# A change to a kernel

A Trainium2 kernel in raw Bass. Each change is traced through the code before it is run; then its result is given, and at the end why.

## The inputs

From the reference program:

~~~python
D_MODEL = 1024
BATCH = 1
SEQ = 512
DEPTH = 1
CHUNK = 64
RWKV_HEADS = 16
RWKV_HEAD_DIM = 64
RWKV_DIM = RWKV_HEADS * RWKV_HEAD_DIM
DECAY_LORA = 64
ICL_LORA = 64
GATE_LORA = 128
RWKV_COLS = 3 * RWKV_DIM + DECAY_LORA + ICL_LORA + GATE_LORA
RWKV_SPLITS = (RWKV_DIM, 2 * RWKV_DIM, 3 * RWKV_DIM, 3 * RWKV_DIM + DECAY_LORA, 3 * RWKV_DIM + DECAY_LORA + ICL_LORA)
GN_EPS = 64e-5
ATT_HQ = 16
ATT_HKV = 4
ATT_GROUP = ATT_HQ // ATT_HKV
ATT_DH = 64
WINDOW = 128
WINDOW_CHUNKS = WINDOW // CHUNK
Q_COLS = ATT_HQ * ATT_DH
KV_COLS = ATT_HKV * ATT_DH
QKV_COLS = Q_COLS + 2 * KV_COLS
N_BRANCH = 2
GATE_COLS = N_BRANCH * D_MODEL
IN_COLS = RWKV_COLS + QKV_COLS + GATE_COLS
D_FF = 2816
CONV_WIDTH = 3
RMS_EPS = 1e-6
NEG_INF = -1e30
kernel_name = 'hybrid_rwkv7_swa_sink_convffn'
_drawn_inputs = setup_inputs
def setup_inputs(seed: int = 0) -> dict:
    key = jax.random.key(seed)
    ks = jax.random.split(key, 32)
    f32 = jnp.float32
    L = DEPTH
    def nrm(k, shape, scale):
        return jax.random.normal(k, shape, f32) * scale
    return {
        'x': nrm(ks[0], (BATCH, SEQ, D_MODEL), 1.0),
        'norm1_g': 1.0 + nrm(ks[1], (L, D_MODEL), 0.05),
        'w_in': nrm(ks[2], (L, D_MODEL, IN_COLS), D_MODEL ** -0.5),
        'rwkv_mu': jax.random.uniform(ks[3], (L, RWKV_COLS), f32),
        'w0': jax.random.uniform(ks[4], (L, RWKV_DIM), f32, -6.0, 0.0),
        'w2': nrm(ks[5], (L, DECAY_LORA, RWKV_DIM), 0.1),
        'a0': nrm(ks[6], (L, RWKV_DIM), 0.5),
        'a2': nrm(ks[7], (L, ICL_LORA, RWKV_DIM), ICL_LORA ** -0.5),
        'g2': nrm(ks[8], (L, GATE_LORA, RWKV_DIM), GATE_LORA ** -0.5),
        'k_k': 0.85 + nrm(ks[9], (L, RWKV_DIM), 0.05),
        'k_a': 1.0 + nrm(ks[10], (L, RWKV_DIM), 0.05),
        'r_k': nrm(ks[11], (L, RWKV_HEADS, RWKV_HEAD_DIM), 0.1),
        'lnx_w': 1.0 + nrm(ks[12], (L, RWKV_DIM), 0.05),
        'lnx_b': nrm(ks[13], (L, RWKV_DIM), 0.02),
        'b_qkv': nrm(ks[14], (L, QKV_COLS), 0.02),
        'attn_sink': nrm(ks[15], (L, ATT_HQ), 1.0),
        'gate_b': nrm(ks[16], (L, GATE_COLS), 0.1),
        'w_proj_a': nrm(ks[17], (L, RWKV_DIM, D_MODEL), RWKV_DIM ** -0.5),
        'w_proj_b': nrm(ks[18], (L, Q_COLS, D_MODEL), Q_COLS ** -0.5),
        'w_out': nrm(ks[19], (L, D_MODEL, D_MODEL), D_MODEL ** -0.5),
        'norm2_g': 1.0 + nrm(ks[20], (L, D_MODEL), 0.05),
        'w_up': nrm(ks[21], (L, D_MODEL, 2 * D_FF), D_MODEL ** -0.5),
        'conv_w': nrm(ks[22], (L, CONV_WIDTH, 2 * D_FF), CONV_WIDTH ** -0.5),
        'conv_b': nrm(ks[23], (L, 2 * D_FF), 0.02),
        'w_down': nrm(ks[24], (L, D_FF, D_MODEL), D_FF ** -0.5),
        'normf_g': 1.0 + nrm(ks[25], (D_MODEL,), 0.05),
    }
def setup_inputs(seed=0):
    import zlib
    import numpy as np
    out = dict(_drawn_inputs(seed))
    spreads = {}
    factors = {'w2': 4.484,
     'k_k': 4.216,
     'k_a': 3.26,
     'lnx_w': 3.757,
     'lnx_b': 8.0,
     'b_qkv': 4.393,
     'attn_sink': 8.0,
     'gate_b': 4.425,
     'conv_b': 4.033}
    for name, (base, spread) in spreads.items():
        noise = np.random.default_rng([zlib.crc32(name.encode()), seed]).standard_normal(out[name].shape)
        drawn = base * np.exp(spread * noise) if base else spread * noise
        out[name] = __import__('jax').numpy.asarray(drawn.astype(out[name].dtype))
    for name, factor in factors.items():
        out[name] = (out[name] * factor).astype(out[name].dtype)
    return out
~~~

## The kernel

This version passes the check below. Parts that the changes do not touch are left out, as marked.

~~~python
from contextlib import ExitStack, contextmanager
import numpy as np
import concourse.bass as bass
from concourse import mybir
F32 = mybir.dt.float32
F32R = mybir.dt.float32r
F16 = mybir.dt.float16
U32 = mybir.dt.uint32
ALU = mybir.AluOpType
ACT = mybir.ActivationFunctionType
AX = mybir.AxisListType.X
P = 128
T = 512
D = 1024
KT = D // P
NT = T // P
C = 128
HD = 64
PAIRS = 8
DFF = 2816
FT = DFF // P
RW = 3328
QKV = 1536
AC = 64
# ... lines 25 to 28 left out
RAW, HL = 4, 2
N_AUX, N_QKV, N_RKV, N_GATE, N_PROJ, N_OUT, N_UP = 0, 2, 14, 38, 54, 70, 78
N_DOWN = N_UP + 2 * FT
N_END = N_DOWN + 3 * KT
DOWN_K = (8, 8, FT - 16)
PARAMS, N_PAR = {}, 0
# ... lines 35 to 42 left out
        self.eng, self.sem, self.base, self.k = eng, sem, 0, 0
# ... lines 44 to 55 left out
def build(nc, x, norm1_g, w_in, rwkv_mu, w0, w2, a0, a2, g2, k_k, k_a, r_k, lnx_w, lnx_b,
          b_qkv, attn_sink, gate_b, w_proj_a, w_proj_b, w_out, norm2_g, w_up, conv_w,
          conv_b, w_down, normf_g, out):
    with ExitStack() as ctx:
        def sb(name, shape, dt=F32):
            return ctx.enter_context(nc.sbuf_tensor(name, shape, dt))
        def sem(name):
            return ctx.enter_context(nc.semaphore(name))
        ident = sb("ident", [P, P])
# ... lines 65 to 74 left out
        col = {name: par[:, o:o + n] for name, (o, n) in PARAMS.items()}
# ... lines 76 to 78 left out
        eps_col = sb("eps_col", [P, 2])
# ... lines 80 to 87 left out
        stat = sb("stat", [P, 16])
# ... lines 89 to 93 left out
        K = 1024
# ... lines 95 to 107 left out
        XHL, ZR, QR, KVR = 0, 32 * K, 80 * K, 96 * K
        WR = KVR + 2 * 2 * (T + AC) * 4
        xh = at(XHL, "xh", [P, KT, T], F32R)
        xl = at(XHL + 16 * K, "xl", [P, KT, T], F32R)
# ... lines 112 to 116 left out
        xt = at(ZR, "xt", [P, NT, D])
# ... lines 118 to 129 left out
        PREP = WR + 15 * K + 128
# ... lines 131 to 166 left out
        yah = at(XHL, "yah", [P, KT, T], F32R)
        yal = at(XHL + 16 * K, "yal", [P, KT, T], F32R)
        ybh = at(ZR + 16 * K, "ybh", [P, KT, T], F32R)
        ybl = at(ZR + 32 * K, "ybl", [P, KT, T], F32R)
        mh = at(ZR, "mh", [P, KT, T], F32R)
        ml = at(QR, "ml", [P, KT, T], F32R)
        gl = at(PREP, "gl", [P, 2, 2, T])
        gs = at(PREP + 12 * K + 32, "gs", [P, 2, 2, T])
        ta = at(KVR + 8 * K, "ta", [P, 2, T])
        xblk = at(KVR + 12 * K, "xblk", [P, 2, NT, P])
        hh = at(ZR, "hh", [P, FT, T], F32R)
        hl = at(ZR + 2 * K * FT, "hl", [P, FT, T], F32R)
        X1 = ZR + 4 * K * FT
        x1 = at(X1, "x1", [P, KT, T])
        sq1 = at(X1 + 16 * K, "sq1", [P, 2, T])
        rs1 = at(X1 + 20 * K, "rs1", [P, T])
        ot = at(X1 + 16 * K, "ot", [P, 2, T])
        junk2 = at(X1 + 23 * K, "junk2", [P, NT, P])
        ysums = at(X1 + 22 * K, "ysums", [P, NT, KT])
# ... lines 186 to 189 left out
        gf = at(X1 + 26 * K, "gf", [P, D])
        yt = at(XHL, "yt", [P, NT, D])
        gates = nc.dram_tensor("gates_scratch", (16, P, T), F32, kind="Internal").ap()
        attn = nc.dram_tensor("attn_scratch", (P, KT, T), F32, kind="Internal").ap()
        ps = [ctx.enter_context(nc.psum_tensor(f"ps{b}", [P, T], F32)) for b in range(8)]
# ... lines 195 to 197 left out
        slot_done = sem("slot_done")
        ps_free = sem("ps_free")
# ... lines 200 to 211 left out
        x_sq = sem("x_sq")
        x_inv = sem("x_inv")
        g1_ready = sem("g1_ready")
        x_scaled = sem("x_scaled")
        x_t = sem("x_t")
        xh_ready = sem("xh_ready")
        xl_ready = sem("xl_ready")
# ... lines 219 to 285 left out
        yl_ready = sem("yl_ready")
        mix_ready = sem("mix_ready")
        mh_ready = sem("mh_ready")
# ... lines 289 to 301 left out
        hh_ready = sem("hh_ready")
        hl_ready = sem("hl_ready")
        gf_in = sem("gf_in")
        y_t = sem("y_t")
# ... lines 306 to 311 stand in the diff
        w_in_v = w_in[0].rearrange("(k p) c -> p k c", p=P)
        w_up_v = w_up[0].rearrange("(k p) c -> p k c", p=P)
        w_down_v = w_down[0].rearrange("(k p) c -> p k c", p=P)
        w_out_v = w_out[0].rearrange("(k p) c -> p k c", p=P)
        w_pa_v = w_proj_a[0].rearrange("(k p) c -> p k c", p=P)
        w_pb_v = w_proj_b[0].rearrange("(h k p) c -> h p k c", h=2, p=HD)
        w_q_v = w_in[0, :, RW:RW + D].rearrange("(k p) (h t c) -> h p k t c", p=P, h=2, c=HD)
# ... lines 319 to 321 left out
        out_v = out[0].rearrange("(j p) c -> p j c", p=P)
# ... lines 323 to 332 left out
        def _(sp):
            def load(n, b, pieces, reuse=True):
                if reuse:
                    sp.wait_ge(w_lo, n - 3)
                for dst, src in pieces:
                    sp.dma_start(dst, src).then_inc(loaded[b], 16)
            def by_k(b, src, kn=KT):
                h = kn // 2
                return [(raw[:, b, 0:h, :], src[:, 0:h]), (raw[:, b, h:kn, :], src[:, h:kn])]
            def by_col(b, lo, hi):
                return [(raw[:, b, :, 0:HD], lo), (raw[:, b, :, HD:P], hi)]
            for j in range(NT):
                sp.dma_start(xt[:, j, :], x_v[:, j, :]).then_inc(x_in[j], 16)
# ... lines 346 to 351 left out
            for h in range(2):
                dst = rows[:, 0, h * HD:(h + 1) * HD]
                sp.dma_start(dst[o:o + 8], bqv[h]).then_inc(rows_in, 16)
                sp.dma_start(dst[o + 8:o + 10], bkv[0][h]).then_inc(rows_in, 16)
                sp.dma_start(dst[o + 10:o + 12], bkv[1][h]).then_inc(rows_in, 16)
# ... lines 357 to 364 left out
            with sp.Fori(0, 6) as i:
                for u in range(4):
                    b = (2 + u) % RAW
                    load(i * 4 + N_RKV + u, b, by_k(b, w_in_v[:, :, bass.ts(i * 4 + u, P)]))
            with sp.Fori(0, 4) as i:
                for u in range(4):
                    b = (2 + u) % RAW
                    load(i * 4 + N_GATE + u, b,
                         by_k(b, w_in_v[:, :, RW + QKV:][:, :, bass.ts(i * 4 + u, P)]))
            with sp.Fori(0, 4) as i:
# ... lines 375 to 381 stand in the diff
                                  (raw[HD:P, b], w_pb_v[1][:, :, cols])]
                    load(i * 4 + N_PROJ + u, b, pieces)
            with sp.Fori(0, 2) as i:
                for u in range(4):
                    b = (2 + u) % RAW
                    load(i * 4 + N_OUT + u, b, by_k(b, w_out_v[:, :, bass.ts(i * 4 + u, P)]))
            with sp.Fori(0, FT // 2) as i:
                for u in range(4):
                    b = (2 + u) % RAW
                    src = w_up_v[:, :, (u % 2) * DFF:][:, :, bass.ts(i * 2 + u // 2, P)]
                    load(i * 4 + N_UP + u, b, by_k(b, src))
            with sp.Fori(0, 2) as i:
                for u in range(12):
                    b = (2 + u) % RAW
# ... lines 396 to 407 stand in the diff
            def diagonal(t, value):
                chain(pool.memset(t[:, :], 0.0))
                chain(pool.affine_select(out=t[:, :], in_=t[:, :], compare_op=ALU.not_equal,
                                         fill=value, base=0, pattern=[[-1, P]],
                                         channel_multiplier=1))
            diagonal(ident, 1.0)
            pool.wait_ge(pool_chain, chain.k)
            pool.memset(eps_col[:, 0:1], 1e-6).then_inc(consts, 1)
# ... lines 416 to 420 left out
            for i in range(3):
                src = conv_w[0][i].rearrange("(n p) -> n p", p=P)
                dst = rows[(i % 2) * 44:(i % 2) * 44 + 44, 1 + i // 2, :]
                pool.dma_start(dst, src).then_inc(rows_in_pool, 16)
# ... lines 425 to 470 left out
            def attention_out(c):
                pool.wait_ge(o_done, c + 1)
                cols = slice(c * AC, (c + 1) * AC)
                pool.dma_start(attn[:, :, cols], q[:, :, cols]).then_inc(q_stored, 16)
            def gate_out(t):
                pool.wait_ge(ps_free, N_GATE + t + 1)
# ... lines 477 to 485 left out
            def attention_back(i):
# ... lines 487 to 490 left out
                dst = qb[:, 2 * i:2 * i + 2, :] if i < 3 else q67[:, :, :]
                pool.dma_start(dst, attn[:, 2 * i:2 * i + 2, :]).then_inc(q_back[i], 16)
# ... lines 493 to 533 left out
            for m in range(2):
                pool.dma_start(xblk[:, m], x_v[:, :, bass.ts(m, P)]).then_inc(xblk_in[m], 16)
            with pool.Fori(0, 3) as i:
                for u in range(2):
                    pool.wait_ge(slot_done, i * 2 + N_OUT + u + 1)
# ... lines 539 to 544 left out
        def _(act):
            chain = Chain(act, act_chain)
            def split(n, b, hb, first=False):
                act.wait_ge(loaded[b], load_values(n, b))
                if not first:
                    act.wait_ge(slot_done, n - 1)
                act.activation(flat(whi[:, hb]), flat(raw[:, b]), ACT.Copy).then_inc(w_hi, 1)
            def table(func):
                act.activation(spare[:, :], eps_col[:, 0:1], func)
            for name, src in (("g1", norm1_g[0]), ("gn2", norm2_g[0]), ("mu", rwkv_mu[0]),
                              ("w0", w0[0]), ("a0", a0[0]), ("kk", k_k[0]), ("bg", gate_b[0])):
                o, n = PARAMS[name]
                act.dma_start(rows[o:o + n, 0, :], src.rearrange("(n p) -> n p", p=P))\
                    .then_inc(g1_in if name == "g1" else rows_in, 16)
            act.wait_ge(consts, 1)
            table(ACT.Sqrt)
            for j in range(NT):
                if j == 2:
                    act.wait_ge(par_t, 1)
                    act.activation(par[:, 0:KT], ps[7][:, 0:KT], ACT.Copy).then_inc(g1_ready, 1)
# ... lines 565 to 580 stand in the diff
            act.activation(par[:, KT:N_PAR], ps[7][:, KT:N_PAR], ACT.Copy).then_inc(par_ready, 1)
            def keep(dst, n, bank, mt):
                act.wait_ge(slot_done, n + 1)
                act.activation(dst, ps[bank][:, :], ACT.Copy, scale=omu[:, mt:mt + 1] if
                               isinstance(mt, int) else omu[:, bass.ds(mt, 1)]).then_inc(half_read, 1)
# ... lines 586 to 591 left out
            act.wait_ge(ps_free, 2)
# ... lines 593 to 595 left out
            def biased(dst, n, bank, func, bias):
                act.wait_ge(slot_done, n + 1)
                act.activation(dst, ps[bank][:, :], func, bias=bias).then_inc(ps_free, 1)
            oq = PARAMS["bq"][0]
            act.wait_ge(ps_free, N_QKV)
# ... lines 601 to 611 left out
            def window(c):
                act.activation(qc[:, :, :], q[:, :, bass.ds(c * AC, AC)], ACT.Copy,
                               scale=HD ** -0.5).then_inc(win_in, 1)
# ... lines 615 to 617 left out
            def values_back(c):
                act.wait_ge(vtok_ps, c + 1)
                act.activation(vtok[:, :, 0:4:3, :],
                               ps[4][:, 0:2 * P].rearrange("p (g h v) -> p g h v", g=2, h=2),
                               ACT.Copy).then_inc(vtok_ready, 1)
            def exponentials(c):
                act.wait_ge(sc_ready, c + 1)
                for u in range(8):
                    act.activation(sc[:, u, :], sc[:, u, :], ACT.Exp, bias=nmx[:, u:u + 1],
                                   accum_out=den[:, u:u + 1])
# ... lines 628 to 634 left out
            def key_norm(n, bank=6):
                act.wait_ge(ss_ps, n + 1)
                act.activation(knorm[:, :], ps[bank][:, 0:2 * NT], ACT.Sqrt).then_inc(norm_ready, 1)
            def key_norm_back(n, bank=6):
                act.wait_ge(kn_ps, n + 1)
                act.activation(kqn[:, :], ps[bank][:, :], ACT.Copy).then_inc(kqn_ready, 1)
            def decay_tanh(n, bank=4):
                act.wait_ge(lora_ps, n * 2 + 1)
                act.activation(t0[:, :], ps[bank][:, :], ACT.Tanh, scale=0.5,
                               bias=whalf[:, n:n + 1]).then_inc(tanh_ready, 1)
            def rate_tanh(n, bank=5):
                act.wait_ge(lora_ps, n * 2 + 2)
                act.activation(t1[:, :], ps[bank][:, :], ACT.Tanh, scale=0.5,
                               bias=ahalf[:, n:n + 1]).then_inc(tanh_ready, 1)
            def exponentials_of(n):
# ... lines 650 to 654 left out
                act.activation(ei[:, :], t0[:, :], ACT.Exp, scale=-1.0).then_inc(exps_ready, 1)
                table(ACT.Sqrt)
            def norm_square(d):
                act.wait_ge(out_ps, d + 1)
                act.activation(ysq[:, :], ps[6][:, :], ACT.Square).then_inc(ysq_ready, 1)
# ... lines 660 to 671 left out
            def weights(n):
                split(n, n % RAW, n % HL)
            def token_copies(n):
# ... lines 675 to 677 left out
                act.activation(flat(btok), ps[0][:, :], ACT.Copy).then_inc(tok_ready, 1)
                act.wait_ge(tok_ps, n * 3 + 3)
                act.activation(flat(ktok), ps[1][:, :], ACT.Copy).then_inc(tok_ready, 1)
            def score_copy(n):
                act.wait_ge(g_ready, n * 8 + 4)
                act.activation(n1[:, :, :, :], gb[:, :, :, 0:C], ACT.Copy).then_inc(n1_ready, 1)
# ... lines 684 to 688 left out
            def invert(n, d, following):
                def transposed(lv):
                    for g in range(2):
                        act.wait_ge(x_ps, n * (2 * LEVELS) + (2 * lv + g + 1))
                        dst, src = group(xx, g), ps[2 * g + 1][:, :]
                        if lv:
                            dst, src = high_half(dst, lv), high_half(src, lv)
                        act.activation(dst, src, ACT.Copy).then_inc(x_ready, 1)
                for lv in range(LEVELS):
                    if lv:
                        transposed(lv - 1)
                        act.wait_ge(y_ps, n * (2 * LEVELS - 2) + (2 * lv - 1))
                        act.activation(low_half(group(yy, 0), lv), low_half(ps[0][:, :], lv),
                                       ACT.Copy).then_inc(y_ready[0], 1)
# ... lines 703 to 714 left out
                for g in range(2):
                    act.wait_ge(r_ps, n * 2 + g + 1)
                    act.activation(v1[:, 2 * g:2 * g + 2].rearrange("p j h t -> p (j h t)"),
                                   ps[2 * g][:, :], ACT.Copy).then_inc(r_ready, 1)
# ... lines 719 to 728 left out
            act.wait_ge(ps_free, N_RKV)
            window(0)
            values(0)
            for t in range(24):
# ... lines 733 to 737 left out
                if t in CHUNK_TILE:
# ... lines 739 to 747 left out
                    if c == 7:
                        act.wait_ge(ps_free, N_RKV + 9)
# ... lines 750 to 788 left out
            weights(N_PROJ + 1)
            act.wait_ge(q_back[3], 16)
            act.wait_ge(bonus_ps, PAIRS)
            act.wait_ge(pair_done, PAIRS - 1)
            act.activation(flat(ybh[:, 6:8]), flat(q67), ACT.Copy).then_inc(yh_ready, 1)
            for i in range(3):
                hi_part(yah, z, i)
# ... lines 796 to 815 stand in the diff
                    if u < 3:
                        split(n + 2, u % RAW, u % 2)
                    act.wait_ge(slot_done, n + 1)
                    act.wait_ge(acc_ready, m + 1)
                    act.activation(sq1[:, 0, :], ps[u % 2][:, :], ACT.Square)\
                        .then_inc(sq1_ready, 1)
                    act.activation(xnh[:, bass.ds(m, 1), :], ps[u % 2][:, :], ACT.Copy,
                                   scale=par[:, bass.ds(m + PARAMS["gn2"][0], 1)])\
                        .then_inc(xnh_ready, 1)
                    act.activation(x1[:, bass.ds(m, 1), :], ps[u % 2][:, :], ACT.Copy)\
                        .then_inc(ps_free, 1)
# ... lines 827 to 829 left out
            act.activation(stat[:, 0:NT], ps[2][:, 0:NT], ACT.Sqrt, scale=1.0 / D,
                           bias=eps_col[:, 0:1]).then_inc(rms_ready, 1)
            act.wait_ge(rms_ps, 1)
            act.activation(rs1[:, :], ps[3][:, :], ACT.Copy).then_inc(rs_ready, 1)
            with act.Fori(0, FT // 2) as i:
                for u in range(4):
                    n, j = i * 4 + N_UP + u, i * 2 + u // 2
                    split(n + 2, u % RAW, u % 2)
                    act.wait_ge(ps_free, n + 1)
                    c, half = (cg, cv)[u % 2], (u % 2) * FT
                    act.activation(c[:, :], sq1[:, u % 2, :], ACT.Identity,
                                   scale=par[:, bass.ds(j + (PARAMS["cw2"][0] + half), 1)],
                                   bias=par[:, bass.ds(j + (PARAMS["cb"][0] + half), 1)])\
# ... lines 843 to 850 left out
            def squares(t):
                act.wait_ge(y_t, t + 1)
                if t:
                    act.wait_ge(y_sq, t)
                for j in range(NT):
                    ins = act.activation(junk2[:, j, :], ps[2 + t % 2][:, j * P:(j + 1) * P],
                                         ACT.Square, accum_out=ysums[:, j, t:t + 1])
# ... lines 858 to 873 stand in the diff
        @block.vector
        def _(dve):
            chain = Chain(dve, dve_chain)
            def split(n, b, hb):
                dve.wait_ge(w_hi, n + 1)
                dve.tensor_tensor(flat(wlo[:, hb]), flat(raw[:, b]), flat(whi[:, hb]).bitcast(F32),
# ... lines 880 to 896 stand in the diff
            dve.wait_ge(par_ready, 1)
            dve.tensor_scalar(whalf[:, :], col["w0"], 0.5, None, ALU.mult)
            dve.tensor_scalar(ahalf[:, :], col["a0"], 0.5, None, ALU.mult)
            dve.tensor_scalar(omu[:, :], col["mu"], -1.0, 1.0, ALU.mult, ALU.add)\
                .then_inc(par_ready, 1)
            om = PARAMS["mu"][0]
            def shift(dst, n, bank, mt):
                dve.wait_ge(half_read, n + 1 if isinstance(n, int) and n < 2 else n - (N_RKV - 2) + 1)
                dve.scalar_tensor_tensor(dst[:, 1:T], ps[bank][:, 0:T - 1],
                                         par[:, bass.ds(mt + om, 1)], dst[:, 1:T], ALU.mult,
                                         ALU.add).then_inc(ps_free, 1)
# ... lines 908 to 914 left out
            def maxima(c):
                mask = notfirst[:, bass.ds(c * AC, P)].unsqueeze(1).to_broadcast([P, 4, P])
                dve.wait_ge(scores_ps, 2 * c + 2)
                for half in range(2):
                    last = dve.tensor_tensor(sc[:, half:8:2, :],
# ... lines 920 to 1001 left out
            def masked(n, f):
                j0, h = (f % 4) // 2 * 2, f % 2
                dst = (gb, gk)[f // 4][:, j0:j0 + 2, h, :]
# ... lines 1005 to 1012 left out
            def add_bonus(d):
                dve.wait_ge(bonus_ps, d + 1)
                dst, bank = (tile(d + 8), 5) if d < PAIRS - 1 else (bp[:, :], 2)
# ... lines 1016 to 1020 left out
            def with_bonus(d):
                product = tile(d + 8) if d < PAIRS - 1 else bp[:, :]
# ... lines 1023 to 1028 left out
            def invert(n, d, following):
                dve.wait_ge(rk_product, n + 1)
                for lv in range(LEVELS):
                    for g in range(2):
                        dve.wait_ge(v_ps, n * (2 * LEVELS) + (2 * lv + g + 1))
                        vg = v1[:, 2 * g:2 * g + 2].rearrange("p j h t -> p (j h t)")
                        if lv == 0:
                            mask = level_mask[:, 0, :].unsqueeze(1).to_broadcast([P, 4, C])
                            dve.tensor_tensor(vg.rearrange("p (u t) -> p u t", t=C),
                                              ps[2 * g][:, :].rearrange("p (u t) -> p u t", t=C),
                                              mask, ALU.mult).then_inc(v_ready, 1)
# ... lines 1040 to 1047 left out
                    if lv == 0:
                        for g in range(2):
# ... lines 1050 to 1052 left out
                            dve.tensor_tensor(yg, vg, ident16[:, :].unsqueeze(1).to_broadcast(
                                [P, 4, C]), ALU.add).then_inc(y_start, 1)
# ... lines 1055 to 1071 left out
                for g in range(2):
                    dve.wait_ge(n_ps, n * 2 + g + 1)
                    dve.tensor_tensor(xf[:, 2 * g:2 * g + 2].rearrange("p j h t -> p (j h t)"),
                                      ps[2 * g][:, :],
                                      xx[:, 2 * g:2 * g + 2].rearrange("p j h t -> p (j h t)"),
                                      ALU.add).then_inc(xf_ready, 1)
            def scan(d, pieces):
# ... lines 1079 to 1082 left out
                for j in range(NT):
# ... lines 1084 to 1093 left out
                    if j < NT - 1:
                        dve.wait_ge(s_ps, d * (NT - 1) + j + 1)
                        dve.scalar_tensor_tensor(stm[:, :], ps[4 + j % 2][:, 0:P],
                                                 carry[:, d % 2, j + 1:j + 2], headones[:, :],
                                                 ALU.mult, ALU.mult).then_inc(s_ready, 1)
# ... lines 1099 to 1101 left out
            def weights(n):
                split(n, n % RAW, n % HL)
            def y_lo(t, i, order):
                dst, src, hi = ((yal, z, yah), (ybl, qb, ybh))[t]
# ... lines 1106 to 1115 left out
            prep = prepare(0)
            dve.wait_ge(ps_free, N_RKV)
            dve.wait_ge(misc_in, 16 * 11)
            for t in range(24):
# ... lines 1120 to 1130 left out
                                    ps[7][:, :].rearrange("p (t s) -> p t s", s=AC))\
                        .then_inc(o_done, 1)
                if t == 22:
                    dve.wait_ge(consts, 3)
# ... lines 1135 to 1145 stand in the diff
            invert(0, None, True)
            for n in range(1, PAIRS):
                scan(n - 1, prepare(n))
                for f in range(4):
# ... lines 1150 to 1161 left out
            scan(PAIRS - 1, [lambda: weights(N_PROJ), lambda: weights(N_PROJ + 1),
                             lambda: add_bonus(PAIRS - 1),
                             lambda: y_lo_of(flat(ybl[:, 6:8]), flat(q67), flat(ybh[:, 6:8]), 3),
                             lambda: y_lo(0, 0, 4), lambda: y_lo(0, 1, 5), lambda: y_lo(0, 2, 6),
                             lambda: y_lo_of(yal[:, 6, :], z[:, 6, :], yah[:, 6, :], 7)])
            deviations(PAIRS - 1)
            scaled_output(PAIRS - 1)
# ... lines 1169 to 1192 stand in the diff
                    n, m = i * 4 + N_OUT + u, i * 4 + u
                    if u < 3:
                        split(n + 2, u % RAW, u % 2)
                    dve.wait_ge(sq1_ready, m + 1)
                    dve.wait_ge(acc_ready, m + 1)
                    dve.tensor_tensor(rs1[:, :], rs1[:, :], sq1[:, 0, :], ALU.add)\
                        .then_inc(acc_ready, 1)
                    dve.wait_ge(xnh_ready, m + 1)
                    dve.wait_ge(ps_free, n + 1)
# ... lines 1202 to 1212 left out
            with chain.loop(FT // 2, 4) as i:
                for u in range(4):
                    n, j = i * 4 + N_UP + u, i * 2 + u // 2
                    c, src, half = (cg, cv)[u % 2], sq1[:, u % 2, :], (u % 2) * FT
                    dve.wait_ge(slot_done, n + 1)
                    dve.tensor_tensor(src, ps[u % 2][:, :], rs1[:, :], ALU.mult)\
                        .then_inc(ps_free, 1)
# ... lines 1220 to 1225 left out
                    dve.scalar_tensor_tensor(
                        c[:, 2:T], sq1[:, u % 2, 0:T - 2],
                        par[:, bass.ds(j + (PARAMS["cw0"][0] + half), 1)], c[:, 2:T],
                        ALU.mult, ALU.add).then_inc(conv_done, 1)
                    if u % 2:
                        dve.wait_ge(conv_done, i * 4 + u + 1)
                        dve.wait_ge(silu_ready, j + 1)
                        dve.tensor_tensor(cv[:, :], cv[:, :], cg[:, :], ALU.mult)\
                            .then_inc(h_ready, 1)
                        dve.wait_ge(hh_ready, j + 1)
                        dve.tensor_tensor(hl[:, bass.ds(j, 1), :], cv[:, :],
# ... lines 1237 to 1275 stand in the diff
                def __init__(self, n, bank, hi, lo, free):
                    self.n, self.bank, self.hi, self.lo, self.free, self.k = n, bank, hi, lo, free, 0
                def __call__(self, count):
                    n, hb, o = self.n, self.n % HL, ps[self.bank][:, :]
                    for _ in range(count):
                        k = self.k
                        if k == 0:
                            pe.wait_ge(w_lo, n + 1)
                            pe.wait_ge(ps_free, self.free)
                        pe.matmul(o, whi[:, hb, k, :], self.hi(k), start=k == 0, stop=False)
                        pe.matmul(o, whi[:, hb, k, :], self.lo(k), start=False, stop=False)
                        ins = pe.matmul(o, wlo[:, hb, k, :], self.hi(k), start=False,
                                        stop=k == KT - 1)
                        if k == KT - 1:
                            ins.then_inc(slot_done, 1)
                        self.k = k + 1
            def product(n, hb, bank, hi, lo, kn=KT, first=True, last=True, tile_n=None,
                        before_last=None, ready=None):
                pe.wait_ge(w_lo, n + 1)
                if first and tile_n is not None:
                    pe.wait_ge(ps_free, tile_n - 1)
                for k in range(kn):
                    if ready:
                        ready(k)
                    pe.matmul(ps[bank][:, :], whi[:, hb, k, :], hi(k), start=first and k == 0,
                              stop=False)
                    pe.matmul(ps[bank][:, :], whi[:, hb, k, :], lo(k), start=False, stop=False)
                    if k == kn - 1 and before_last:
                        before_last()
                    ins = pe.matmul(ps[bank][:, :], wlo[:, hb, k, :], hi(k), start=False,
                                    stop=last and k == kn - 1)
                ins.then_inc(slot_done, 1)
# ... lines 1308 to 1334 stand in the diff
                    product(n, u % 2, u % 2, xs(xh), xs(xl), tile_n=n)
            def attention_scores(c):
                pe.wait_ge(win_in, c + 1)
                for t in range(0, 8, 2):
                    for half in range(2):
                        hs = slice(half * HD, (half + 1) * HD)
# ... lines 1341 to 1353 left out
            def small_products(n, banks=(4, 5)):
                cols = slice(n * P, (n + 1) * P)
# ... lines 1356 to 1389 left out
            def scores(n, d, fill):
                pe.wait_ge(ops_ready, n + 1)
                if n == 0:
                    pe.wait_ge(ps_free, N_GATE)
# ... lines 1394 to 1568 left out
            for t in range(24):
# ... lines 1570 to 1582 left out
                if t - 1 in CHUNK_TILE:
# ... lines 1584 to 1587 left out
                    for u in range(8):
                        if u % 4 == 0:
                            pe.wait_ge(pt_ready, c * 2 + u // 4 + 1)
                        g, ii, half = u // 4, (u // 2) % 2, u % 2
# ... lines 1592 to 1610 left out
            for n in range(1, PAIRS):
                table = FILL if n < PAIRS - 1 else FILL_LAST
                pe.wait_ge(xf_ready, n * 2)
                pe.wait_ge(kqn_ready, n + 1)
                pe.wait_ge(tanh_ready, n * 2 + 2)
                scan(n - 1, by(FILL))
# ... lines 1617 to 1623 stand in the diff
            gate(PAIRS - 1, 3)
            pe.wait_ge(yl_ready, 3)
            scan(PAIRS - 1, lambda place: tb(1))
            tb(1)
            norm_var(PAIRS - 1)
# ... lines 1629 to 1646 stand in the diff
            with pe.Fori(1, 4) as i:
                for u in range(4):
                    projection(i, u)
            with pe.Fori(0, 2) as i:
                for u in range(4):
# ... lines 1652 to 1657 left out
                    product(n, u % 2, u % 2, xs(mh), xs(ml), tile_n=n, before_last=residual,
                            ready=(lambda k: pe.wait_ge(ml_ready, k + 1)) if u == 0 else None)
            first = Tile(N_UP, 0, xs(xnh), xs(xnl), N_UP - 1)
# ... lines 1661 to 1674 left out
            def up_tile(i, u):
                n = i * 4 + N_UP + u
                product(n, u % 2, u % 2, xs(xnh), xs(xnl), tile_n=n)
            for u in range(1, 4):
                up_tile(0, u)
# ... lines 1680 to 1703 stand in the diff
def kernel(**inputs):
    import concourse.bacc as bacc
    from concourse.bass_utils import run_bass_kernel_spmd
    nc = bacc.Bacc("TRN2", target_bir_lowering=False, num_devices=1)
# ... lines 1708 to 1716 left out
~~~

## The check

Each version is built for the chip and then run in the instruction-level simulator with its race detector on. The run must end, and the outputs must be finite and agree with the reference within bounds. A version can fail by a data race, a semaphore race, a deadlock, NaN or inf, wrong values, a read of memory that it has not written, or a refusal by the build. The simulator fills memory that was never written with NaN and refuses most reads of bytes that still belong to an earlier tile.

## Change 1, to the kernel above

~~~diff
--- before.py
+++ after.py
@@ -306,6 +306,7 @@
         y_gained = sem("y_gained")
         ysum_ready = sem("ysum_ready")
         y_sq = sem("y_sq")
+        y_sq_half = sem("y_sq_half")
         y_rms = sem("y_rms")
         out_ready = [sem(f"out_ready{e}") for e in range(2)]
         stored = sem("stored")
@@ -375,7 +376,7 @@
                 for u in range(4):
                     b = (2 + u) % RAW
                     cols = bass.ts(i * 2 + u // 2, P)
-                    if u % 2 == 0:
+                    if u % 2:
                         pieces = by_k(b, w_pa_v[:, :, cols])
                     else:
                         pieces = [(raw[0:HD, b], w_pb_v[0][:, :, cols]),
@@ -396,12 +397,13 @@
                     m, s = divmod(u, 3)
                     src = w_down_v[:, 8 * s:8 * s + DOWN_K[s], bass.ts(i * 4 + m, P)]
                     load(i * 12 + N_DOWN + u, b, by_k(b, src, DOWN_K[s]))
-            for n in range(N_END, N_END + 2):
-                load(n, n % RAW, by_k(n % RAW, w_down_v[:, 0:2, 0:P], 2))
-            for j in range(NT):
-                sp.wait_ge(out_ready[j % 2], j // 2 + 1)
-                sp.dma_start(out_v[:, j, :], yt[:, j, :]).then_inc(stored, 16)
-            sp.wait_ge(stored, 16 * NT)
+            h = D // 2
+            for j, cols, e, count in ((0, slice(0, h), 0, 1), (0, slice(h, D), 0, 2),
+                                      (1, slice(0, D), 1, 1), (2, slice(0, D), 0, 3),
+                                      (3, slice(0, D), 1, 2)):
+                sp.wait_ge(out_ready[e], count)
+                sp.dma_start(out_v[:, j, cols], yt[:, j, cols]).then_inc(stored, 16)
+            sp.wait_ge(stored, 16 * (NT + 1))
         @block.gpsimd
         def _(pool):
             chain = Chain(pool, pool_chain)
@@ -565,16 +567,14 @@
                 act.wait_ge(x_in[j], 16)
                 chain(act.activation(junk[:, :], xt[:, j, :], ACT.Square,
                                      accum_out=stat[:, j:j + 1]))
-            act.activation(stat[:, 4:8], stat[:, 0:4], ACT.Sqrt, scale=1.0 / D,
-                           bias=eps_col[:, 0:1]).then_inc(x_sq, 1)
-            act.wait_ge(x_inv, 1)
-            act.activation(xt[:, 3, :], xt[:, 3, :], ACT.Copy, scale=stat[:, 11:12])\
-                .then_inc(x_scaled, 1)
+                if j % 2:
+                    act.activation(stat[:, 3 + j:5 + j], stat[:, j - 1:j + 1], ACT.Sqrt,
+                                   scale=1.0 / D, bias=eps_col[:, 0:1]).then_inc(x_sq, 1)
             split(0, 0, 0, first=True)
             act.wait_ge(g1_ready, 1)
             for k in range(KT):
                 act.wait_ge(x_t, k + 1)
-                act.activation(xh[:, k, :], ps[2 + k % 4][:, :], ACT.Copy,
+                act.activation(xh[:, k, :], ps[k][:, :], ACT.Copy,
                                scale=col["g1"][:, k:k + 1]).then_inc(xh_ready, 1)
             split(1, 1, 1, first=True)
             act.wait_ge(par_t, 2)
@@ -796,20 +796,25 @@
             act.activation(yah[:, 6, :], z[:, 6, :], ACT.Copy).then_inc(yh_ready, 1)
             norm_square(PAIRS - 1)
             deviation(PAIRS - 1)
+            weights(N_PROJ + 2)
             act.wait_ge(pair_done, PAIRS)
             act.activation(yah[:, 7, :], z[:, 7, :], ACT.Copy).then_inc(yh_ready, 1)
-            with act.Fori(0, 4) as i:
+            def projections(i, first=False):
                 for u in range(4):
                     n, m = i * 4 + N_PROJ + u, i * 2 + u // 2
                     if u % 2 == 0:
                         act.wait_ge(gate_in[u // 2], i * 32 + 32)
                         act.activation(flat(gs[:, u // 2]), flat(gl[:, u // 2]), ACT.Sigmoid)\
                             .then_inc(gate_ready, 1)
-                    split(n + 2, u % RAW, u % 2)
+                    if u or not first:
+                        split(n + 2, u % RAW, u % 2)
                     if u % 2:
                         act.wait_ge(mix_ready, m + 1)
-                        act.activation(mh[:, bass.ds(m, 1), :], ta[:, u // 2, :], ACT.Copy)\
-                            .then_inc(mh_ready, 1)
+                        act.activation(mh[:, bass.ds(m, 1), :], ta[:, u // 2, :].unsqueeze(1),
+                                       ACT.Copy).then_inc(mh_ready, 1)
+            projections(0, first=True)
+            with act.Fori(1, 4) as i:
+                projections(i)
             with act.Fori(0, 2) as i:
                 for u in range(4):
                     n, m = i * 4 + N_OUT + u, i * 4 + u
@@ -858,16 +863,26 @@
                 ins.then_inc(y_sq, 1)
             table(ACT.Sqrt)
             for u in range(24):
-                split(N_DOWN + u + 2, u % RAW, u % 2)
-                if u % 12 in (3, 6, 9):
+                if u < 22:
+                    split(N_DOWN + u + 2, u % RAW, u % 2)
+                if u % 3 == 0 and u:
                     squares(u // 3 - 1)
-                if u % 12 == 11:
-                    squares(u // 3)
+            act.wait_ge(y_t, KT)
+            act.wait_ge(y_sq, KT - 1)
+            for j in range(NT):
+                if j == NT // 2:
+                    act.wait_ge(y_gained, KT)
+                ins = act.activation(junk2[:, j, :],
+                                     ps[3 + j // 2][:, (j % 2) * P:(j % 2 + 1) * P], ACT.Square,
+                                     accum_out=ysums[:, j, KT - 1:KT])
+                if j == NT // 2 - 1:
+                    ins.then_inc(y_sq_half, 1)
+            ins.then_inc(y_sq, 1)
             act.wait_ge(ysum_ready, 1)
             act.activation(stat[:, 4:8], stat[:, 0:4], ACT.Sqrt, scale=1.0 / D,
                            bias=eps_col[:, 0:1]).then_inc(y_rms, 1)
             act.wait_ge(ysum_ready, 2)
-            act.wait_ge(y_gained, KT)
+            act.wait_ge(y_gained, KT + 1)
             for j in (1, 3):
                 act.activation(yt[:, j, :], yt[:, j, :], ACT.Copy, scale=stat[:, 8 + j:9 + j])\
                     .then_inc(out_ready[1], 1)
@@ -880,17 +895,19 @@
                                   ALU.subtract).then_inc(w_lo, 1)
             def lo_part(dst, src, hi, s, k):
                 dve.tensor_tensor(dst, src, hi.bitcast(F32), ALU.subtract).then_inc(s, k)
-            dve.wait_ge(x_sq, 1)
-            dve.reciprocal(stat[:, 8:12], stat[:, 4:8]).then_inc(x_inv, 1)
-            dve.wait_ge(x_inv, 1)
-            for j in range(NT - 1):
-                dve.tensor_scalar(xt[:, j, :], xt[:, j, :], stat[:, 8 + j:9 + j], None, ALU.mult)\
-                    .then_inc(x_scaled, 1)
+            for half in range(2):
+                dve.wait_ge(x_sq, half + 1)
+                dve.reciprocal(stat[:, 8 + 2 * half:10 + 2 * half],
+                               stat[:, 4 + 2 * half:6 + 2 * half]).then_inc(x_inv, 1)
+                dve.wait_ge(x_inv, half + 1)
+                for j in (2 * half, 2 * half + 1):
+                    dve.tensor_scalar(xt[:, j, :], xt[:, j, :], stat[:, 8 + j:9 + j], None,
+                                      ALU.mult).then_inc(x_scaled, 1)
             split(0, 0, 0)
             dve.wait_ge(g1_ready, 1)
             for k in range(KT):
                 dve.wait_ge(xh_ready, k + 1)
-                dve.scalar_tensor_tensor(xl[:, k, :], ps[2 + k % 4][:, :], col["g1"][:, k:k + 1],
+                dve.scalar_tensor_tensor(xl[:, k, :], ps[k][:, :], col["g1"][:, k:k + 1],
                                          xh[:, k, :].bitcast(F32), ALU.mult, ALU.subtract)\
                     .then_inc(xl_ready, 1)
             split(1, 1, 1)
@@ -1135,11 +1152,9 @@
                     key_norms(0)
                     decays(0)
                 if t == 23:
-                    for piece in prep[:5]:
+                    for piece in prep:
                         piece()
                 rkv(t)
-            for piece in prep[5:]:
-                piece()
             for f in range(8):
                 masked(0, f)
             value_tokens(0)
@@ -1169,24 +1184,29 @@
             with_bonus(PAIRS - 1)
             gated(PAIRS - 1, 3)
             y_lo_of(yal[:, 7, :], z[:, 7, :], yah[:, 7, :], 8)
-            with dve.Fori(0, 4) as i:
+            weights(N_PROJ + 2)
+            def projections(i, first=False):
                 for u in range(4):
                     n, m = i * 4 + N_PROJ + u, i * 2 + u // 2
-                    split(n + 2, u % RAW, u % 2)
+                    if u or not first:
+                        split(n + 2, u % RAW, u % 2)
                     dve.wait_ge(slot_done, n + 1)
                     if u % 2 == 0:
                         dve.wait_ge(gate_ready, m + 1)
-                        dve.tensor_tensor(ta[:, u // 2, :], ps[0][:, :], gs[:, u // 2, 0, :],
+                        dve.tensor_tensor(ta[:, u // 2, :], ps[0][:, :], gs[:, u // 2, 1, :],
                                           ALU.mult).then_inc(ps_free, 1)
                     else:
-                        dve.tensor_tensor(gs[:, u // 2, 1, :], ps[1][:, :], gs[:, u // 2, 1, :],
+                        dve.tensor_tensor(gs[:, u // 2, 0, :], ps[1][:, :], gs[:, u // 2, 0, :],
                                           ALU.mult).then_inc(ps_free, 1)
                         dve.wait_ge(ps_free, n + 1)
-                        dve.tensor_tensor(ta[:, u // 2, :], ta[:, u // 2, :], gs[:, u // 2, 1, :],
+                        dve.tensor_tensor(ta[:, u // 2, :], ta[:, u // 2, :], gs[:, u // 2, 0, :],
                                           ALU.add).then_inc(mix_ready, 1)
                         dve.wait_ge(mh_ready, m + 1)
                         lo_part(ml[:, bass.ds(m, 1), :], ta[:, u // 2, :].unsqueeze(1),
                                 mh[:, bass.ds(m, 1), :], ml_ready, 1)
+            projections(0, first=True)
+            with dve.Fori(1, 4) as i:
+                projections(i)
             dve.memset(rs1[:, :], 0.0).then_inc(acc_ready, 1)
             with dve.Fori(0, 2) as i:
                 for u in range(4):
@@ -1237,39 +1257,44 @@
                                           hh[:, bass.ds(j, 1), :].bitcast(F32),
                                           ALU.subtract).then_inc(hl_ready, 1)
             dve.wait_ge(gf_in, 16)
-            def gained(t, b):
+            def gained(t):
                 dve.wait_ge(y_sq, t + 1)
-                cols = bass.ds(t * P, P)
-                ins = dve.tensor_tensor(yt[:, :, cols],
-                                        ps[2 + b][:, :].rearrange("p (j c) -> p j c", c=P),
-                                        gf[:, cols].unsqueeze(1).to_broadcast([P, NT, P]),
-                                        ALU.mult)
-                ins.then_inc(y_gained, 1)
-            with dve.Fori(0, 2) as i:
-                for u in range(12):
-                    n = i * 12 + N_DOWN + u
-                    if u < 11:
-                        split(n + 2, u % RAW, u % 2)
-                    if u in (3, 6, 9):
-                        gained(i * 4 + u // 3 - 1, (u // 3 - 1) % 2)
-                    if u % 3 == 2:
-                        m = i * 4 + u // 3
-                        xm = x1[:, bass.ds(m, 1), :]
-                        dve.wait_ge(slot_done, n + 1)
-                        dve.tensor_tensor(ot[:, (u // 3) % 2, :].unsqueeze(1), xm,
-                                          ps[(u // 3) % 2][:, :].unsqueeze(1), ALU.add)\
-                            .then_inc(ps_free, 1)
-                split(i * 12 + N_DOWN + 13, 3, 1)
-                gained(i * 4 + 3, 1)
+                cols = slice(t * P, (t + 1) * P)
+                dve.tensor_tensor(yt[:, :, cols],
+                                  ps[2 + t % 2][:, :].rearrange("p (j c) -> p j c", c=P),
+                                  gf[:, cols].unsqueeze(1).to_broadcast([P, NT, P]),
+                                  ALU.mult).then_inc(y_gained, 1)
+            for u in range(24):
+                n = N_DOWN + u
+                if u < 22 and u != 11:
+                    split(n + 2, u % RAW, u % 2)
+                if u % 3 == 0 and u:
+                    gained(u // 3 - 1)
+                if u % 3 == 2:
+                    m = u // 3
+                    dve.wait_ge(slot_done, n + 1)
+                    dve.tensor_tensor(ot[:, m % 2, :], x1[:, m, :], ps[m % 2][:, :], ALU.add)\
+                        .then_inc(ps_free, 1)
+                if u == 11:
+                    split(n + 2, u % RAW, u % 2)
+            last = slice((KT - 1) * P, KT * P)
+            dve.wait_ge(y_t, KT)
+            for b in (1, 0):
+                if b == 0:
+                    dve.wait_ge(y_sq_half, 1)
+                dve.tensor_tensor(yt[:, 2 * b:2 * b + 2, last],
+                                  ps[3 + b][:, 0:2 * P].rearrange("p (j c) -> p j c", c=P),
+                                  gf[:, last].unsqueeze(1).to_broadcast([P, 2, P]),
+                                  ALU.mult).then_inc(y_gained, 1)
             dve.wait_ge(y_sq, KT)
             dve.tensor_reduce(stat[:, 0:4], ysums[:, :, :], AX, ALU.add).then_inc(ysum_ready, 1)
             dve.wait_ge(y_rms, 1)
             dve.reciprocal(stat[:, 8:12], stat[:, 4:8]).then_inc(ysum_ready, 1)
             dve.wait_ge(ysum_ready, 2)
-            dve.wait_ge(y_gained, KT)
-            for j in (0, 2):
-                dve.tensor_scalar(yt[:, j, :], yt[:, j, :], stat[:, 8 + j:9 + j], None, ALU.mult)\
-                    .then_inc(out_ready[0], 1)
+            dve.wait_ge(y_gained, KT + 1)
+            for j, cols in ((0, slice(0, D // 2)), (0, slice(D // 2, D)), (2, slice(0, D))):
+                dve.tensor_scalar(yt[:, j, cols], yt[:, j, cols], stat[:, 8 + j:9 + j], None,
+                                  ALU.mult).then_inc(out_ready[0], 1)
         @block.tensor
         def _(pe):
             class Tile:
@@ -1308,27 +1333,25 @@
             pe.wait_ge(consts, 1)
             pe.wait_ge(g1_in, 16)
             pe.transpose(ps[7][:, 0:KT], rows[0:KT, 0, :], ident[0:KT, 0:KT]).then_inc(par_t, 1)
-            pe.wait_ge(x_scaled, NT)
-            for k in range(KT):
-                if k >= 4:
-                    pe.wait_ge(xl_ready, k - 3)
-                for j in range(NT):
-                    ins = pe.transpose(ps[2 + k % 4][:, j * P:(j + 1) * P],
-                                       xt[:, j, k * P:(k + 1) * P], ident[:, :])
-                ins.then_inc(x_t, 1)
+            pe.wait_ge(g1_ready, 1)
+            for j in range(NT):
+                pe.wait_ge(x_scaled, j + 1)
+                for k in range(KT):
+                    ins = pe.transpose(ps[k][:, j * P:(j + 1) * P], xt[:, j, k * P:(k + 1) * P],
+                                       ident[:, :])
+                    if j == NT - 1:
+                        ins.then_inc(x_t, 1)
+            def xs(t):
+                return lambda k: t[:, k, :]
+            product(0, 0, 0, xs(xh), xs(xl), ready=lambda k: pe.wait_ge(xl_ready, k + 1))
             pe.wait_ge(rows_in, 16 * 12)
             pe.wait_ge(rows_in_pool, 16 * 8)
-            pe.wait_ge(g1_ready, 1)
             o = 0
             for i, n in enumerate(PAR_ROWS):
                 ins = pe.transpose(ps[7][:, o:o + n], rows[0:n, i, :], ident[0:n, 0:n])
                 o += n
             ins.then_inc(par_t, 1)
-            def xs(t):
-                return lambda k: t[:, k, :]
-            for n in range(2):
-                product(n, n % 2, n % 2, xs(xh), xs(xl),
-                        ready=(lambda k: pe.wait_ge(xl_ready, k + 1)) if n == 0 else None)
+            product(1, 1, 1, xs(xh), xs(xl))
             def tiles(i, n0):
                 for u in range(4):
                     n = i * 4 + n0 + u
@@ -1617,7 +1640,7 @@
                 scores(n, n - 1, lambda: filler(1))
                 invert(n, n - 1, n < PAIRS - 1, by(table))
             assert filler.t == 15 and filler.tile.k == KT
-            tta, tb = (Tile(N_PROJ + u, u, xs((yah, ybh)[u]), xs((yal, ybl)[u]), N_PROJ + u - 1)
+            tb, tta = (Tile(N_PROJ + u, u, xs((ybh, yah)[u]), xs((ybl, yal)[u]), N_PROJ + u - 1)
                        for u in range(2))
             pe.wait_ge(xf_ready, 2 * PAIRS)
             bonus(PAIRS - 1, 2)
@@ -1629,18 +1652,16 @@
             tb(2)
             deviations(PAIRS - 1)
             pe.wait_ge(yl_ready, 4)
-            tb(1)
+            tb(2)
             for k in range(3):
                 pe.wait_ge(yl_ready, 5 + k)
                 tta(2)
-            pe.wait_ge(yl_ready, 8)
-            tta(1)
-            pe.wait_ge(yl_ready, 9)
-            tta(1)
-            tb(1)
+            for k in range(2):
+                pe.wait_ge(yl_ready, 8 + k)
+                tta(1)
             def projection(i, u):
                 n = i * 4 + N_PROJ + u
-                hi, lo = ((yah, yal), (ybh, ybl))[u % 2]
+                hi, lo = ((ybh, ybl), (yah, yal))[u % 2]
                 product(n, u % 2, u % 2, xs(hi), xs(lo), tile_n=n)
             for u in range(2, 4):
                 projection(0, u)
@@ -1680,24 +1701,27 @@
             with pe.Fori(1, FT // 2) as i:
                 for u in range(4):
                     up_tile(i, u)
-            def turn_output(t, b):
+            def turn_output(t):
                 pe.wait_ge(ps_free, t + (N_DOWN + 1))
                 for j in range(NT):
-                    ins = pe.transpose(ps[2 + b][:, j * P:(j + 1) * P],
-                                       ot[:, b, j * P:(j + 1) * P], ident[:, :])
+                    if t < KT - 1:
+                        dst = ps[2 + t % 2][:, j * P:(j + 1) * P]
+                    else:
+                        dst = ps[3 + j // 2][:, (j % 2) * P:(j % 2 + 1) * P]
+                    ins = pe.transpose(dst,
+                                       ot[:, t % 2, j * P:(j + 1) * P], ident[:, :])
                 ins.then_inc(y_t, 1)
-            with pe.Fori(0, 2) as i:
-                for u in range(12):
-                    n = i * 12 + N_DOWN + u
-                    m, s = divmod(u, 3)
-                    product(n, u % 2, m % 2, lambda k: hh[:, 8 * s + k, :],
-                            lambda k: hl[:, 8 * s + k, :], kn=DOWN_K[s], first=s == 0,
-                            last=s == 2, tile_n=i * 4 + N_DOWN + m,
-                            ready=(lambda k: pe.wait_ge(hl_ready, 8 * s + k + 1)) if m == 0
-                            else None)
-                    if s == 0 and m:
-                        turn_output(i * 4 + m - 1, (m - 1) % 2)
-                turn_output(i * 4 + 3, 1)
+            def down(u):
+                n, (m, s) = N_DOWN + u, divmod(u, 3)
+                product(n, u % 2, m % 2, lambda k: hh[:, 8 * s + k, :],
+                        lambda k: hl[:, 8 * s + k, :], kn=DOWN_K[s], first=s == 0, last=s == 2,
+                        tile_n=N_DOWN + m,
+                        ready=(lambda k: pe.wait_ge(hl_ready, 8 * s + k + 1)) if m == 0 else None)
+            for u in range(24):
+                down(u)
+                if u % 3 == 0 and u:
+                    turn_output(u // 3 - 1)
+            turn_output(KT - 1)
 _INS = ["x", "norm1_g", "w_in", "rwkv_mu", "w0", "w2", "a0", "a2", "g2", "k_k", "k_a", "r_k",
         "lnx_w", "lnx_b", "b_qkv", "attn_sink", "gate_b", "w_proj_a", "w_proj_b", "w_out",
         "norm2_g", "w_up", "conv_w", "conv_b", "w_down", "normf_g"]
~~~

### Trace

1. The hunks, in order.
   - `y_sq_half` is a new semaphore.
   - SP swaps the `w_pa`/`w_pb` loads, drops the loads for `N_END` and `N_END+1`, and stores in five pieces.
   - ACT opening: Sqrt runs in halves (`stat`), and `xh` reads `ps[k]`.
   - ACT middle: `weights(N_PROJ + 2)` is added, and projection trip 0 is peeled (`gs`, `ta`, `mh`).
   - ACT ending: `squares` are re-spaced, and the last one is split over `ps[3]`/`ps[4]`.
   - DVE opening: reciprocal and scaling run in halves, and `xl` reads `ps[k]`.
   - DVE middle: all of `prep` moves before `rkv(23)`, the `gs` halves swap, and trip 0 is peeled.
   - DVE ending: the loop is unrolled, with a split last `gained` and three output pieces.
   - PE: x transposes go to banks 0 to 7, `product(0)` moves ahead of the parameter transposes, `tb` and `tta` swap banks and slots, and the down loop is unrolled.

2. Opening statistics. At j=1 the Sqrt reads `stat[:, 0:2]` and writes `4:6`; at j=3 it reads `2:4` and writes `6:8`. `x_sq` becomes 1, then 2. DVE waits `half + 1`, takes reciprocals into `8:10` and `10:12`, waits `x_inv` 1 and 2 on itself, and scales j=0,1 and then 2,3. `x_scaled` reaches 4. The Sqrt follows `chain(...)` directly, and the body of Chain is left out; the pair is now read after its own two squares in the same form. ACT's square of row j precedes the Sqrt whose increment DVE awaits, and the ScalarE queue is strict FIFO in the Trainium skill's PSUM page. So `xt` is scaled only after it was read.

3. Bank 7 now holds two things: the g1 transpose and x tile k=7. Can the x transpose overwrite g1 before it is copied? PE has `pe.wait_ge(g1_ready, 1)` before the j loop, and `g1_ready` rides on the ACT copy out of `ps[7]`. ACT reaches that copy at j=2 after `par_t` 1, which PE posts first. There is no cycle: scaling rows 0 and 1 needs only the Sqrt at j=1.

4. Transposes with j outside. Bank k receives columns 0:128, 128:256, 256:384 and 384:512 in four visits, none of which accumulates, so cleared bits lose no data. `x_t` is posted at j=3, for k=0..7. Matmuls complete in program order, so `x_t >= k+1` covers all four quarters. ACT reads bank k while PE writes banks k+1 and up; DVE reads bank k only after `xh_ready` k+1. No two engines share a bank.

5. Does `product(0)` into bank 0 overwrite x tile 0 before it is read? `ready(0)` waits `xl_ready` 1, the DVE read of `ps[0]`, itself after ACT's read. By k=7 `xl_ready` is 8, so bank 7 is free for the parameter transposes and bank 1 for `product(1, ...)`. ACT's `split(0)` precedes its `xh` loop and DVE's `split(0)` its `xl` loop, so `w_lo` 1 arrives. ACT's wait for `par_t` 2 follows `split(1)` with `first=True`, which needs no slot. PE gets there.

6. `prep` before `rkv(23)`. The bodies of `prepare`, of `rkv`, of ACT's loop at t=23 and of the PE loop are left out. From printed lines: PE tile t=23 is number 37. If its wait follows the `tile_n - 1` rule, it needs `ps_free` 36, which shift t=21 supplies. `scores` for n=0 waits `ps_free` N_GATE after `ops_ready`; that holds only PE work after the prep. No printed line makes a prep input depend on shift 23. This remains the unseen risk.

7. Branch swap. Even u loads `w_pb` in two pieces and uses `ybh`/`ybl` on bank 0; DVE multiplies it by `gs[.., 1, :]`. Odd u loads `w_pa` in two pieces, uses `yah`/`yal` on bank 1, and takes `gs[.., 0, :]`. SP, PE and DVE agree, and each load is still 2 × 16, so the `loaded` counts hold.

8. `tb` and `tta`. The generator gives tb = tile 54, bank 0, and tta = tile 55, bank 1. In the old order tb had X + 1 + 2 + 1 + 1 steps, now X + 1 + 2 + 2: the same eight, with k=6 and 7 after `yl_ready` 4, where `ybl[:, 6:8]` is complete. tta takes 2+2+2 at 5, 6, 7 and 1+1 at 8, 9: eight. tb finishes first, so `slot_done` 55 means tile 54, as the count requires. Is bank 0 free while tb runs inside the last scan? `pe.wait_ge(xf_ready, 2 * PAIRS)` stands before it, after which the reads of `ps[0]` for `xf` are done. The printed scan reads use banks 4 to 6, and bonus and gate are passed 2 and 3. The banks of `deviations` are left out.

9. `weights(N_PROJ + 2)` on ACT: slot 56 % 4 = 0, half 0, wait `slot_done` 55. Could PE need ACT beyond this point to finish tb? tb needs `norm_var`, `deviations` and `yl_ready` 4. ACT's `norm_square` and `deviation` are issued earlier, and the DVE low part of `ybl[:, 6:8]` needs only the earlier `yh_ready`. The pending `yah[:, 7]` copy matters to tta, not to tb. DVE's split 56 waits `w_hi` 57, hence follows tb too. Trip 0 then skips u=0 on both engines, so 56 is split once. PE's projection of tile 56 waits `ps_free` 55, posted by DVE at u=0, which needs no further split.

10. Peeled trip: `gate_in` is 32 for i=0 and 64 for i=1. The next sigmoid over `gs[:, 0]` follows ACT's own wait on `mix_ready` for that half, after DVE's reads. `ta[...].unsqueeze(1)` gives [P,1,T] to match `mh`.

11. Down loop. N_DOWN = 122, so the raw slot of tile 124+u is u % 4 and the half u % 2. Splits stop at u=21, tile 145, the last loaded. At u=3 ACT's split 127 waits `slot_done` 126 (tile 125 done), then `squares(0)` waits `y_t` 1, which PE posts after `down(3)`. `turn_output(0)` waits `ps_free` 123, DVE's add at u=2. Middle: at u=11 DVE adds m=3 and then splits 135; PE's `down(12)` needs only tile 134's split from u=10, `turn_output(3)` needs the add, and `down(13)` needs 135. Last: u=21 gives `squares(6)` and `gained(6)`; `turn_output(7)` waits `ps_free` 130, the add at u=23, which stands behind `gained(6)` on DVE.

12. Bank and `ot` reuse. `turn_output(t)` waits for add t, which is issued after `gained(t-1)`, which waited `y_sq` t. So banks 2 and 3 are fully read two tiles back. `ot[:, m % 2]` is rewritten after `gained(m-2)`, hence after `y_t`. `down` for m waits `ps_free` N_DOWN+m-1, the read of m-2.

13. The final tile: j=0,1 go to `ps[3]` and j=2,3 to `ps[4]`. DVE takes `ps[4]` first (b=1) while ACT squares `ps[3]`. Do they meet on a bank? ACT waits `y_gained` 8 before j=2: seven earlier increments plus b=1. DVE waits `y_sq_half` 1 before b=0. The halves exchange cleanly; neither waits for something behind itself. ACT's `y_sq` 7 covers `junk2`. `y_sq` ends at 8, `y_gained` at 9, and both later waits use KT + 1.

14. Stores. DVE posts `out_ready[0]` for row 0 left, row 0 right and row 2; SP waits 1, 2, 3 for those pieces. ACT posts 1 and 3; SP waits 1, 2. `stored` gets 5 × 16 = 16 × (NT + 1). These agree.

15. Weighing. No printed line yields a fault. The riskiest new access is the shared reading of banks 3 and 4, closed by `act.wait_ge(y_gained, KT)` with `dve.wait_ge(y_sq_half, 1)`; next is bank 7, closed by `pe.wait_ge(g1_ready, 1)`. The remaining doubt is the hidden bodies around `prep` and `deviations`. The forecast is a pass.

Verdict before the run: it passes the check (chance of passing: 77 in 100).

### Result

The version passed the check. It also gave the right result on a Trainium2 chip.

## Why change 1 passed

A near version failed with a data race:

~~~text
PsumBankConflict: PSUM bank conflict (core 0): Activation READ(ps3) and the earlier DVE READ(ps3) both use PSUM bank 3, partitions 0-31, and nothing orders them: the earlier instruction is DVE instruction #1113 and engine Activation is only synchronized with DVE instructions through #1112.
Prior Instruction I-4506 : DVE TensorTensor wait:S[y_t]>=8 out=[dt.float32@yt_127_set+896:[[4096, 128], [1024, 4], [1, 128]]] in=[dt.float32@ps3_set:[[512, 128], [1, 512]], dt.float32@gf_126_set+896:[[1024, 128], [0, 4], [1, 128]]] op=AluOpType.mult  update:S[y_gained]++1
[cut]
~~~

From that version to this one (the hunks that bear on the fault; one other is left out):

~~~diff
--- before.py
+++ after.py
@@ -307,4 +307,5 @@
         ysum_ready = sem("ysum_ready")
         y_sq = sem("y_sq")
+        y_sq_half = sem("y_sq_half")
         y_rms = sem("y_rms")
         out_ready = [sem(f"out_ready{e}") for e in range(2)]
@@ -866,10 +868,20 @@
                 if u % 3 == 0 and u:
                     squares(u // 3 - 1)
-            squares(KT - 1)
+            act.wait_ge(y_t, KT)
+            act.wait_ge(y_sq, KT - 1)
+            for j in range(NT):
+                if j == NT // 2:
+                    act.wait_ge(y_gained, KT)
+                ins = act.activation(junk2[:, j, :],
+                                     ps[3 + j // 2][:, (j % 2) * P:(j % 2 + 1) * P], ACT.Square,
+                                     accum_out=ysums[:, j, KT - 1:KT])
+                if j == NT // 2 - 1:
+                    ins.then_inc(y_sq_half, 1)
+            ins.then_inc(y_sq, 1)
             act.wait_ge(ysum_ready, 1)
             act.activation(stat[:, 4:8], stat[:, 0:4], ACT.Sqrt, scale=1.0 / D,
                            bias=eps_col[:, 0:1]).then_inc(y_rms, 1)
             act.wait_ge(ysum_ready, 2)
-            act.wait_ge(y_gained, KT)
+            act.wait_ge(y_gained, KT + 1)
             for j in (1, 3):
                 act.activation(yt[:, j, :], yt[:, j, :], ACT.Copy, scale=stat[:, 8 + j:9 + j])\
@@ -1247,8 +1259,5 @@
             dve.wait_ge(gf_in, 16)
             def gained(t):
-                if t < KT - 1:
-                    dve.wait_ge(y_sq, t + 1)
-                else:
-                    dve.wait_ge(y_t, t + 1)
+                dve.wait_ge(y_sq, t + 1)
                 cols = slice(t * P, (t + 1) * P)
                 dve.tensor_tensor(yt[:, :, cols],
@@ -1269,5 +1278,13 @@
                 if u == 11:
                     split(n + 2, u % RAW, u % 2)
-            gained(KT - 1)
+            last = slice((KT - 1) * P, KT * P)
+            dve.wait_ge(y_t, KT)
+            for b in (1, 0):
+                if b == 0:
+                    dve.wait_ge(y_sq_half, 1)
+                dve.tensor_tensor(yt[:, 2 * b:2 * b + 2, last],
+                                  ps[3 + b][:, 0:2 * P].rearrange("p (j c) -> p j c", c=P),
+                                  gf[:, last].unsqueeze(1).to_broadcast([P, 2, P]),
+                                  ALU.mult).then_inc(y_gained, 1)
             dve.wait_ge(y_sq, KT)
             dve.tensor_reduce(stat[:, 0:4], ysums[:, :, :], AX, ALU.add).then_inc(ysum_ready, 1)
@@ -1275,5 +1292,5 @@
             dve.reciprocal(stat[:, 8:12], stat[:, 4:8]).then_inc(ysum_ready, 1)
             dve.wait_ge(ysum_ready, 2)
-            dve.wait_ge(y_gained, KT)
+            dve.wait_ge(y_gained, KT + 1)
             for j, cols in ((0, slice(0, D // 2)), (0, slice(D // 2, D)), (2, slice(0, D))):
                 dve.tensor_scalar(yt[:, j, cols], yt[:, j, cols], stat[:, 8 + j:9 + j], None,
@@ -1688,5 +1705,9 @@
                 pe.wait_ge(ps_free, t + (N_DOWN + 1))
                 for j in range(NT):
-                    ins = pe.transpose(ps[2 + t % 2][:, j * P:(j + 1) * P],
+                    if t < KT - 1:
+                        dst = ps[2 + t % 2][:, j * P:(j + 1) * P]
+                    else:
+                        dst = ps[3 + j // 2][:, (j % 2) * P:(j % 2 + 1) * P]
+                    ins = pe.transpose(dst,
                                        ot[:, t % 2, j * P:(j + 1) * P], ident[:, :])
                 ins.then_inc(y_t, 1)
~~~

The near version broke at the last output tile, where ACT squares and DVE gain multiplies both read the transposed tile from PSUM. The near version let them run together: for the last tile `gained` waited only `dve.wait_ge(y_t, t + 1)`, and `squares(KT - 1)` read the same `ps[3]`. The message names that pair: an Activation read of ps3 against DVE I-4506, which carries `wait:S[y_t]>=8`, with nothing ordering them. The rule is in the Trainium skill's PSUM page and in the message: two engines may not use one bank and quadrant at once, reads against reads included.

This version spreads the tile over two banks with `dst = ps[3 + j // 2][:, (j % 2) * P:(j % 2 + 1) * P]`. DVE starts with b=1 on `ps[4]` while ACT squares j=0,1 on `ps[3]`. They then exchange: ACT passes `act.wait_ge(y_gained, KT)` only after seven earlier gains plus the `ps[4]` one, and DVE passes `dve.wait_ge(y_sq_half, 1)` only after ACT's j=1 square. Neither awaits something behind itself, so there is no deadlock. `y_gained` ends at 9, matching `KT + 1`. Earlier tiles stay serialised by `dve.wait_ge(y_sq, t + 1)`.

The trace in hindsight. The forecast was right. Step 13 decided it: it asked whether the engines meet on a bank and closed that with the two exchange waits, the lines the near version lacked. Step 2 left the body of Chain unseen; steps 6 and 8 rested on left-out bodies (`prepare`, `rkv`, the banks of `deviations`). The simulator pass settles those doubts for the check, and the chip run gave the right result, though it does not by itself prove the ordering on every schedule.

To carry over. When a change lets ScalarE and VectorE work on one PSUM tile in parallel, check that at each moment they are on different banks (or quadrants), two reads included, and that a semaphore orders the exchange in both directions.
